# A change to a kernel

A Trainium2 kernel in Tile. Each change is traced through the code before it is run; then its result is given, and at the end why.

## The inputs

From the reference program:

~~~python
D_MODEL = 1024
BATCH = 1
SEQ = 2048
DEPTH = 1
DEC_BATCH = 1
DEC_SEQ = 256
PAST_LEN = 128
HEAD_DIM = D_MODEL // 16
N_HEADS = 8
N_KV_HEADS = 2
GQA_GROUP = N_HEADS // N_KV_HEADS
WINDOW = 128
BLOCK = 128
N_FOURIER_GROUPS = 4
FOURIER_GROUP_WIDTH = D_MODEL // 16
N_MEM = 256
N_MEM_HEADS = 4
ATTN_WIDTH = N_HEADS * HEAD_DIM
KV_WIDTH = N_KV_HEADS * HEAD_DIM
FOURIER_WIDTH = N_FOURIER_GROUPS * FOURIER_GROUP_WIDTH
MEM_WIDTH = N_MEM_HEADS * HEAD_DIM
MIX_WIDTH = ATTN_WIDTH + FOURIER_WIDTH + MEM_WIDTH
IN_WIDTH = ATTN_WIDTH + 2 * KV_WIDTH + FOURIER_WIDTH + MEM_WIDTH
D_FF = 4 * D_MODEL
EPS = 1e-6
NEG_INF = -1e30
kernel_name = "hymba_style_window_gqa_fnet_memory_encoder"
_drawn_inputs = setup_inputs
def setup_inputs(seed: int = 0) -> dict:
    key = jax.random.key(seed)
    ks = jax.random.split(key, 16)
    f32 = jnp.float32
    def gain(k, shape):
        return 1.0 + 0.02 * jax.random.normal(k, shape, f32)
    return {
        'x_prompt': jax.random.normal(ks[0], (BATCH, SEQ, D_MODEL), f32),
        'x_sample': jax.random.normal(ks[1], (DEC_BATCH, DEC_SEQ, D_MODEL), f32),
        'mem_prompt': jax.random.normal(ks[2], (BATCH, N_MEM, D_MODEL), f32),
        'mem_sample': jax.random.normal(ks[3], (DEC_BATCH, N_MEM, D_MODEL), f32),
        'g_mix': gain(ks[4], (DEPTH, D_MODEL)),
        'w_in': jax.random.normal(ks[5], (DEPTH, D_MODEL, IN_WIDTH), f32) * D_MODEL ** -0.5,
        'g_mem': gain(ks[6], (DEPTH, D_MODEL)),
        'w_mem_kv': jax.random.normal(ks[7], (DEPTH, D_MODEL, 2 * MEM_WIDTH), f32) * D_MODEL ** -0.5,
        'sinks': 0.5 * jax.random.normal(ks[8], (DEPTH, N_HEADS), f32),
        'g_grp': gain(ks[9], (DEPTH, MIX_WIDTH)),
        'w_out': jax.random.normal(ks[10], (DEPTH, MIX_WIDTH, D_MODEL), f32) * MIX_WIDTH ** -0.5,
        'g_ffn': gain(ks[11], (DEPTH, D_MODEL)),
        'w_ff1': jax.random.normal(ks[12], (DEPTH, D_MODEL, D_FF), f32) * D_MODEL ** -0.5,
        'w_ff2': jax.random.normal(ks[13], (DEPTH, D_FF, D_MODEL), f32) * D_FF ** -0.5,
        'g_final': gain(ks[14], (D_MODEL,)),
    }
def setup_inputs(seed=0):
    import zlib
    import numpy as np
    out = dict(_drawn_inputs(seed))
    spreads = {}
    factors = {'g_mix': 2.911,
     'g_mem': 4.924,
     'sinks': 36.392,
     'g_grp': 3.672,
     'g_ffn': 3.72,
     'g_final': 8.228}
    for name, (base, spread) in spreads.items():
        noise = np.random.default_rng([zlib.crc32(name.encode()), seed]).standard_normal(out[name].shape)
        drawn = base * np.exp(spread * noise) if base else spread * noise
        out[name] = __import__('jax').numpy.asarray(drawn.astype(out[name].dtype))
    for name, factor in factors.items():
        out[name] = (out[name] * factor).astype(out[name].dtype)
    return out
~~~

## The kernel

This version passes the check below. Parts that the changes do not touch are left out, as marked.

~~~python
from contextlib import ExitStack
import numpy as np
import concourse.bass as bass
import concourse.tile as tile
from concourse import mybir
from concourse._compat import with_exitstack
F32 = mybir.dt.float32
F32R = mybir.dt.float32r
BF16 = mybir.dt.bfloat16
AF = mybir.ActivationFunctionType
ALU = mybir.AluOpType
AX = mybir.AxisListType
PSUM = bass.MemoryType.PSUM
DRAM = bass.MemoryType.DRAM
P = 128
D = 1024
KT = D // P
S0, S1 = 2048, 256
T = S0 + S1
NB0, NB1 = S0 // P, S1 // P
NBLK = NB0 + NB1
NH, NMH, HD = 8, 4, 64
NQ = NH + NMH
INW = 1280
# ... lines 25 to 27 left out
BIG = 1e30
CH = 768
NCH = T // CH
CT = CH // P
# ... lines 32 to 38 left out
def _tables():
    ident = np.eye(P, dtype=np.float32)
# ... lines 41 to 44 left out
    bias = np.where(dist[:, None, :] <= P, slopes[None, :, None] * dist[:, None, :], np.float32(BIG))
    bias = np.ascontiguousarray(bias.astype(np.float32))
# ... lines 47 to 69 left out
def _channel_order():
    lo, mid, hi = [], [], []
# ... lines 72 to 80 left out
def trunk(ctx, tc, x, mem, w_in, w_mem, w_out, w1, w2, g_mix, g_mem, g_grp, g_ffn,
          g_final, sinks, ident_d, bias_d, cdft_d, seq_d, flip_d, y):
    nc = tc.nc
    pe, act, dve, pool, sp = nc.tensor, nc.scalar, nc.vector, nc.gpsimd, nc.sync
    def mm(out, lhsT, rhs, start, stop):
        pe.matmul(out, lhsT, rhs, start=start, stop=stop)
    def hi_of(out, src, scale=1.0):
        act.activation(out, src, AF.Copy, scale=scale)
    def lo_of(out, src, hi, eng=None):
        (eng or dve).tensor_tensor(out=out, in0=src, in1=hi.bitcast(F32), op=ALU.subtract)
    cpool = ctx.enter_context(tc.tile_pool(name="consts", bufs=1))
    dpool = ctx.enter_context(tc.tile_pool(name="scratch", bufs=1, space=DRAM))
    ident = cpool.tile([P, P], F32, name="ident")
# ... lines 94 to 96 left out
    Qd = dpool.tile([NBLK, P, NQ, P], F32R, name="Qd")
    Kd = dpool.tile([P, 2, 2, T], F32R, name="Kd")
    Vd = dpool.tile([NBLK, P, 2, 2, HD], F32R, name="Vd")
    Kmd = dpool.tile([2, P, NMH, 2, 2 * P], F32R, name="Kmd")
    Vmd = dpool.tile([2, P, 2, NMH, 2, HD], F32R, name="Vmd")
    Yd0 = dpool.tile([S0, 2 * P], F32, name="Yd0")
    Yd1 = dpool.tile([S1, 2 * P], F32, name="Yd1")
    X2d = dpool.tile([T, D], F32, name="X2d")
# ... lines 105 to 116 stand in the diff
        def norm_transposed(src, gbc, name):
            xs = []
# ... lines 119 to 125 stand in the diff
                dve.scalar_tensor_tensor(out=xt, in0=xt, scalar=st, in1=gbc, op0=ALU.mult, op1=ALU.mult)
                xs.append(xt)
            hh, hl = [], []
            for kp in range(KT // 2):
                ps = pst.tile([P, 2, 2, P], F32, tag="t", name=f"tp_{name}_{kp}")
                for j in range(2):
                    for i in range(2):
                        k = 2 * kp + j
# ... lines 134 to 142 left out
        def proj_T(ps, wh, wl, hh, hl):
            for k in range(KT):
                mm(ps, wh(k), hh[k], k == 0, False)
                mm(ps, wh(k), hl[k], False, False)
                mm(ps, wl(k), hh[k], False, k == KT - 1)
        def proj_N(ps, wh, wl, hh, hl, i):
            t = slice(i * P, (i + 1) * P)
            for k in range(KT):
                mm(ps, hh[k][:, t], wh(k), k == 0, False)
                mm(ps, hh[k][:, t], wl(k), False, False)
                mm(ps, hl[k][:, t], wh(k), False, k == KT - 1)
# ... lines 154 to 156 left out
        for kq in range(2):
            wm.append([fpool.tile([P, 4, 512], F32R, tag="F8", bufs=5, name=f"wm{c}_{kq}") for c in "hl"])
# ... lines 159 to 173 left out
        for r in range(2):
            if r == 1:
                memT.append(norm_transposed(mem[256:512, :], gmem, "m1"))
            hh, hl = memT[r]
# ... lines 178 to 192 left out
            psv = ps.rearrange("p i (h d) -> p i h d", h=NMH)
# ... lines 194 to 196 left out
        for k in range(KT):
            wh = apool.tile([P, INW], F32R, name=f"winh_{k}")
            wl = apool.tile([P, INW], F32R, name=f"winl_{k}")
            for a, b in ((0, 640), (640, 1280)):
                s = stage4k(f"wins_{k}_{a}")
                sp.dma_start(s[:, 0:b - a], w_in[k * P:(k + 1) * P, a:b])
                hi_of(wh[:, a:b], s[:, 0:b - a])
                lo_of(wl[:, a:b], s[:, 0:b - a], wh[:, a:b])
# ... lines 205 to 226 stand in the diff
                    pg = psg.tile([P, 2, 2, P], F32, tag="g", name=f"pg_{g}")
                    for i in range(2):
                        for m in range(2):
                            t = slice(i * P, (i + 1) * P)
# ... lines 231 to 238 stand in the diff
                    lo_of(kt[:, 1], ps[:, 0], kt[:, 0])
                    for dup in range(2):
                        for kv in range(2):
# ... lines 242 to 248 stand in the diff
                                 vt.rearrange("p b v l d -> p b (v l d)").bitcast(F32))
                else:
                    q = apool.tile([P, 2, 2, 2, P], F32R, tag="Qs", bufs=2, name=f"q_{g}_{mp}")
                    qv = q.rearrange("p b j e t -> p e j b t")
                    pv = ps.rearrange("p j (b t) -> p j b t", b=2)
                    for e in range(2):
                        a = slice(e * HD, (e + 1) * HD)
                        o = slice((1 - e) * HD, (2 - e) * HD)
                        for j in range(2):
                            act.activation(qv[a, e, j], pv[a, j], AF.Copy, scale=-0.125)
                            dve.scalar_tensor_tensor(out=qv[o, e, j], in0=pv[a, j], scalar=-0.125,
                                                     in1=qv[a, e, j].bitcast(F32), op0=ALU.mult, op1=ALU.subtract)
                    h0 = {0: 0, 1: 4, 4: 8}[mp]
                    sp.dma_start(Qd[2 * g:2 * g + 2, :, h0:h0 + 4].rearrange("b p h t -> p b (h t)").bitcast(F32),
                                 q.rearrange("p b j e t -> p b (j e t)").bitcast(F32))
        for g in range(8):
            group(g)
        flip = fpool.tile([P, P], F32, name="flip")
# ... lines 267 to 277 stand in the diff
            seq = fpool.tile([P, 2, 2, P], F32R, tag="seq", bufs=2, name=f"seq_{ti}")
            pool.dma_start(seq, seq_d[ti])
            Mh = fpool.tile([P, 2, 2, P], F32R, tag="Mh", bufs=2, name=f"Mh_{ti}")
            Ml = fpool.tile([P, 2, 2, P], F32R, tag="Ml", bufs=2, name=f"Ml_{ti}")
            po = psg.tile([P, 2, P], F32, tag="g", name=f"po_{ti}")
            if M2 is not None:
                M = M1
                hi_of(Mh, M)
# ... lines 286 to 297 left out
                        mm(po[:, :, cc], seq[:, c, l], mt[:, 0, :, cc], n == 0, n == 2)
            yr = fpool.tile([P, 256], F32, tag="yr", bufs=2, name=f"yr_{ti}")
            qs = fpool.tile([P, 2, 62], F32, tag="qs", bufs=1, name=f"qs_{ti}")
            act.activation(qs, po[:, :, 66:128], AF.Copy)
            sub(yr[:, 0:124].rearrange("p (m c) -> p m c", m=2), po[:, :, 0:62], qs)
            add(yr[:, 132:256].rearrange("p (m c) -> p m c", m=2), po[:, :, 0:62], qs)
            act.activation(yr[:, 124:132].rearrange("p (m c) -> p m c", m=2), po[:, :, 62:66], AF.Copy)
            st = fpool.tile([P, 1], F32, tag="fst", bufs=2, name=f"fst_{ti}")
# ... lines 306 to 330 stand in the diff
        fg = f8("ffg")
        for j in range(1, 4):
            sub(fg[:, j - 1], o[:, j], o[:, 8 - j])
            add(fg[:, j + 2], o[:, j], o[:, 8 - j])
        f = lambda j: fg[:, j - 1]
        gg = lambda j: fg[:, j + 2]
        a = lambda j: ab[:, j]
# ... lines 338 to 347 left out
        p_, q_, pi_, qi_, r_, s_, ri_, si_ = (w[:, i] for i in range(8))
# ... lines 349 to 358 left out
        A, B = slice(0, 66), slice(66, 128)
        def pair(t1, re, ni_pos, ni_neg):
# ... lines 361 to 383 left out
        bneg = fpool.tile([P, 2 * P], F32, name="bneg")
        dve.tensor_scalar(out=bneg, in0=b(2), scalar1=-1.0, scalar2=0.0, op0=ALU.mult, op1=ALU.add)
        pair(2, lin(v[:, 4], C2, b(0), PL), lin(v[:, 5], C2, b(2), PL), lin(v[:, 5], -C2, bneg, PL))
        pair(6, lin(v[:, 4], -C2, b(0), PL), lin(v[:, 5], C2, bneg, PL), lin(v[:, 5], -C2, b(2), PL))
        z1 = fpool.tile([P, 2, 2 * P], F32, tag="M", bufs=2, name="z1")
        add(z1[:, 0], X1[:, 0], X1[:, 1])
        sub(z1[:, 1], X1[:, 0], X1[:, 1])
# ... lines 391 to 434 stand in the diff
            sp.dma_start(km.bitcast(F32), Kmd[r].bitcast(F32))
# ... lines 436 to 559 stand in the diff
                try:
                    next(feed[0])
# ... lines 562 to 625 stand in the diff
            return xs
        def transpose_tile(XT, xs, c, i):
            for g in range(2):
                t = ps_t.tile([P, 4, P], F32, tag="t", name=f"tf_{c}_{i}_{g}")
                for j in range(4):
                    pe.transpose(t[:, j], xs[:, (4 * g + j) * P:(4 * g + j + 1) * P], ident)
                h = XT[0][:, 4 * g:4 * g + 4, i * P:(i + 1) * P]
                l = XT[1][:, 4 * g:4 * g + 4, i * P:(i + 1) * P]
                hi_of(h, t)
# ... lines 635 to 641 stand in the diff
                    yield from transpose_tile(XT, xs, c, i)
            return XT, gen()
        GF = 2
        def ffn1(c, XT, f):
# ... lines 646 to 652 stand in the diff
                ns = slice(n * half, (n + 1) * half)
                for k in range(KT):
                    mm(ps, hv[:, k], XT[0][:, k, ns], k == 0, False)
# ... lines 656 to 665 stand in the diff
            return (hh, hl) + w
        def ffn2(c, acc, j, parts, side):
            for i in range(CT):
                ts_ = slice(i * P, (i + 1) * P)
                for n in range(2):
                    ns = slice(n * 512, (n + 1) * 512)
                    ps = ps_y.tile([P, 512], F32, tag="y", name=f"y_{c}_{j}_{i}_{n}")
                    last = len(parts) - 1
                    for q, (hh, hl, wh, wl) in enumerate(parts):
# ... lines 675 to 694 stand in the diff
            sp.dma_start(y[r0:r0 + P, :], at)
        XT, g = make_xt(0)
# ... lines 697 to 707 stand in the diff
                    ffn2(c, acc, j - 1, prev, side)
                prev = parts
            ffn2(c, acc, NF // GF - 1, prev, side)
            if c + 1 < NCH:
# ... lines 712 to 717 stand in the diff
    v = {n: np.asarray(a) for n, a in inputs.items()}
    order = _channel_order()
    rows = np.concatenate([np.arange(512), 512 + order, np.arange(768, 1024)])
    ident, bias, cdft, seq = _tables()
    feeds = [
        ("x", np.concatenate([v["x_prompt"][0], v["x_sample"][0]], axis=0)),
        ("mem", np.concatenate([v["mem_prompt"][0], v["mem_sample"][0]], axis=0)),
# ... lines 725 to 743 left out
    for name, a in feeds:
        a = np.ascontiguousarray(a)
        arrays[f"in_{name}_dram"] = a
        args.append(nc.dram_tensor(f"in_{name}_dram", a.shape, mybir.dt.from_np(a.dtype), kind="ExternalInput").ap())
# ... lines 748 to 753 left out
~~~

## The check

Each version is built for the chip and then run in the instruction-level simulator with its race detector on. The run must end, and the outputs must be finite and agree with the reference within bounds. A version can fail by a data race, a semaphore race, a deadlock, NaN or inf, wrong values, a read of memory that it has not written, or a refusal by the build. The simulator fills memory that was never written with NaN and refuses most reads of bytes that still belong to an earlier tile. Tile gives a tile its slot at its first write; tiles of one tag take their slots in the order in which the code first writes them, while other ready work may be reordered; a deadlock over slots is found when the kernel is built. The race detector takes semaphore waits and drains, with what follows from them, as order. Queue order serves between TensorE's matmuls and transposes, except in the row-tile case below; on another engine it does not order a compute instruction's write after an earlier compute instruction's read, whatever the distance. It also counts as data races, when nothing orders them, two engines on one PSUM bank and 32-partition quadrant, reads included; two matmuls from different row tiles of one tiling mode into one bank and quadrant; and two Pool instructions in which different Q7 cores both read or both write the same 16 partitions, the cores being counted from each operand's start partition. A wait on an engine's compute instruction covers its earlier compute instructions. Most reads of SBUF or PSUM bytes last written under another tensor's name are refused, padding included.

## Change 1, to the kernel above

~~~diff
--- before.py
+++ after.py
@@ -105,12 +105,16 @@
     def rstd_of(st, width):
         pool.tensor_scalar(out=st, in0=st, scalar1=1.0 / width, scalar2=EPS, op0=ALU.mult, op1=ALU.add)
         pool.tensor_tensor(out=st, in0=st, in1=mhalf[:, 0:1], op=ALU.pow)
-    with ExitStack() as ph:
-        fpool = ph.enter_context(tc.tile_pool(name="four", bufs=1))
-        apool = ph.enter_context(tc.tile_pool(name="inproj", bufs=1))
-        pst = ph.enter_context(tc.tile_pool(name="ps_t", bufs=2, space=PSUM))
-        psm = ph.enter_context(tc.tile_pool(name="ps_m", bufs=4, space=PSUM))
-        psg = ph.enter_context(tc.tile_pool(name="ps_g", bufs=2, space=PSUM))
+    def region(stack, side, name, bufs=1, space=None):
+        kw = {} if space is None else {"space": space}
+        return stack.enter_context(tc.tile_pool(name=name, bufs=bufs, side=side, reuse_waits="tile", **kw))
+    left, right = ExitStack(), ExitStack()
+    if True:
+        fpool = region(left, "left", "four")
+        psg = region(left, "left", "ps_g", 2, PSUM)
+        apool = region(right, "right", "inproj")
+        pst = region(right, "right", "ps_t", 2, PSUM)
+        psm = region(right, "right", "ps_m", 4, PSUM)
         cdft = apool.tile([P, 2, P], F32R, name="cdft")
         def stage4k(name):
             return apool.tile([P, D], F32, tag="x", bufs=4, name=name)
@@ -119,7 +123,7 @@
             for i in range(2):
                 xt = stage4k(f"x_{name}_{i}")
                 sp.dma_start(xt, src[i * P:(i + 1) * P, :])
-                jk = apool.tile([P, D], BF16, tag="junk", bufs=1, name=f"jk_{name}_{i}")
+                jk = apool.tile([P, D], BF16, tag="Ks", bufs=1, name=f"jk_{name}_{i}")
                 st = apool.tile([P, 1], F32, tag="st", bufs=4, name=f"st_{name}_{i}")
                 act.activation(jk, xt, AF.Square, accum_out=st)
                 rstd_of(st, D)
@@ -205,22 +209,28 @@
             win.append((wh, wl))
         def winc(c, lo, hi):
             return lambda k: win[k][c][:, lo:hi]
-        X = [fpool.tile([P, 8, 2 * P], F32, tag="F8", bufs=5, name=f"X{i}") for i in range(2)]
+        def f8(name):
+            return fpool.tile([P, 8, 2 * P], F32, tag="F8", bufs=5, name=name)
+        TT = dve.tensor_tensor
+        def add(o, a, b):
+            TT(out=o, in0=a, in1=b, op=ALU.add)
+        def sub(o, a, b):
+            TT(out=o, in0=a, in1=b, op=ALU.subtract)
+        X = f8("X")
+        fe, fo = f8("fe"), f8("fo")
         X1 = fpool.tile([P, 2, 2 * P], F32, name="X1")
         def group(g):
             hh, hl = norm_transposed(x[g * 256:(g + 1) * 256, :], gmix, f"x{g}")
             cs = slice(g * 256, (g + 1) * 256)
             for mp in (3, 2, 0, 1, 4):
                 ps = psm.tile([P, 2, 256], F32, tag="m", name=f"pj_{g}_{mp}")
-                if mp == 2:
-                    proj_T(ps[:, 0], winc(0, 512, 640), winc(1, 512, 640), hh, hl)
-                    for i in range(2):
-                        proj_N(ps[:, 1, i * P:(i + 1) * P], winc(0, 640, 768), winc(1, 640, 768), hh, hl, i)
-                else:
+                if True:
                     for j in range(2):
                         m = 2 * mp + j
                         proj_T(ps[:, j], winc(0, m * P, (m + 1) * P), winc(1, m * P, (m + 1) * P), hh, hl)
                 if mp == 3:
+                    if g >= 4:
+                        xg = X1 if g == 8 else fpool.tile([P, 2, 2 * P], F32, tag="xg", bufs=1, name=f"xg_{g}")
                     u = [apool.tile([P, 2, 256], F32R, tag=f"u{c}", bufs=1, name=f"u{c}_{g}") for c in "hl"]
                     hi_of(u[0], ps)
                     lo_of(u[1], ps, u[0])
@@ -231,8 +241,12 @@
                             mm(pg[:, i, m], u[0][:, m, t], cdft[:, 0], True, False)
                             mm(pg[:, i, m], u[0][:, m, t], cdft[:, 1], False, False)
                             mm(pg[:, i, m], u[1][:, m, t], cdft[:, 0], False, True)
-                    dst = X[g // 4][:, (g % 4) * 2:(g % 4) * 2 + 2] if g < 8 else X1
+                    dst = X[:, g * 2:g * 2 + 2] if g < 4 else xg
                     act.activation(dst, pg.rearrange("p i m c -> p i (m c)"), AF.Copy)
+                    if 4 <= g < 8:
+                        js = slice(2 * (g - 4), 2 * (g - 4) + 2)
+                        add(fe[:, js], X[:, js], dst)
+                        sub(fo[:, js], X[:, js], dst)
                 elif mp == 2:
                     kt = apool.tile([P, 2, 256], F32R, tag="Ks", bufs=1, name=f"ks_{g}")
                     hi_of(kt[:, 0], ps[:, 0])
@@ -242,7 +256,12 @@
                             sp.dma_start(Kd[dup * HD:(dup + 1) * HD, kv, :, cs].bitcast(F32),
                                          kt[kv * HD:(kv + 1) * HD].bitcast(F32))
                     vt = apool.tile([P, 2, 2, 2, HD], F32R, tag="Vs", bufs=1, name=f"vs_{g}")
-                    psv = ps[:, 1].rearrange("p (i v d) -> p i v d", i=2, v=2)
+                    vT = apool.tile([P, 256], F32, tag="vT", bufs=1, name=f"vT_{g}")
+                    act.activation(vT, ps[:, 1], AF.Copy)
+                    pv = pst.tile([P, 2, P], F32, tag="t", name=f"pv_{g}")
+                    for i in range(2):
+                        pe.transpose(pv[:, i], vT[:, i * P:(i + 1) * P], ident)
+                    psv = pv.rearrange("p i (v d) -> p i v d", v=2)
                     hi_of(vt[:, :, :, 0], psv)
                     lo_of(vt[:, :, :, 1], psv, vt[:, :, :, 0])
                     sp.dma_start(Vd[2 * g:2 * g + 2].rearrange("b p v l d -> p b (v l d)").bitcast(F32),
@@ -267,11 +286,6 @@
         sp.dma_start(flip, flip_d)
         ggf = fpool.tile([P, 256], F32, name="ggf")
         sp.dma_start(ggf, g_grp[512:768].partition_broadcast(P))
-        TT = dve.tensor_tensor
-        def add(o, a, b):
-            TT(out=o, in0=a, in1=b, op=ALU.add)
-        def sub(o, a, b):
-            TT(out=o, in0=a, in1=b, op=ALU.subtract)
         def axpy(o, a, c, b, op):
             dve.scalar_tensor_tensor(out=o, in0=a, scalar=c, in1=b, op0=ALU.mult, op1=op)
         def emit_tile(ti, M1, M2, outs):
@@ -306,25 +320,21 @@
             jk = fpool.tile([P, 256], BF16, tag="fjk", bufs=1, name=f"fjk_{ti}")
             act.activation(jk, yr, AF.Square, accum_out=st)
             rstd_of(st, 256)
-            yn = fpool.tile([P, 256], F32, tag="yn", bufs=3, name=f"yn_{ti}")
+            yn = fpool.tile([P, 256], F32, tag="yn", bufs=2, name=f"yn_{ti}")
             dve.scalar_tensor_tensor(out=yn, in0=yr, scalar=st, in1=ggf, op0=ALU.mult, op1=ALU.mult)
             sp.dma_start(outs[0], yn)
             if len(outs) > 1:
-                ym = fpool.tile([P, 256], F32, tag="yn", bufs=3, name=f"ym_{ti}")
+                ym = fpool.tile([P, 256], F32, tag="yn", bufs=2, name=f"ym_{ti}")
                 for a, b, n in ((0, 132, 124), (124, 124, 8), (132, 0, 124)):
                     dve.scalar_tensor_tensor(out=ym[:, a:a + n], in0=yr[:, b:b + n], scalar=st,
                                              in1=ggf[:, a:a + n], op0=ALU.mult, op1=ALU.mult)
                 pr = psg.tile([P, 256], F32, tag="g", name=f"pr_{ti}")
                 pe.matmul(pr, flip, ym, start=True, stop=True)
-                yf = fpool.tile([P, 256], F32, tag="yn", bufs=3, name=f"yf_{ti}")
+                yf = fpool.tile([P, 256], F32, tag="yn", bufs=2, name=f"yf_{ti}")
                 act.activation(yf, pr, AF.Copy)
                 sp.dma_start(outs[1], yf)
-        def f8(name):
-            return fpool.tile([P, 8, 2 * P], F32, tag="F8", bufs=5, name=name)
-        e, o = f8("fe"), f8("fo")
-        add(e, X[0], X[1])
-        sub(o, X[0], X[1])
         group(8)
+        e, o = fe, fo
         ab = f8("fab")
         add(ab[:, 0:4], e[:, 0:4], e[:, 4:8])
         sub(ab[:, 4:8], e[:, 0:4], e[:, 4:8])
@@ -391,44 +401,38 @@
         Yv1 = Yd1.rearrange("(t r) c -> r t c", r=2)
         for t1 in range(2):
             emit_tile(9 + t1, z1[:, t1], None, [Yv1[t1]])
-    with ExitStack() as ph:
-        bp = ph.enter_context(tc.tile_pool(name="mix", bufs=1))
-        ps_s = ph.enter_context(tc.tile_pool(name="ps_s", bufs=2, space=PSUM))
-        ps_t = ph.enter_context(tc.tile_pool(name="ps_tt", bufs=2, space=PSUM))
-        ps_o = ph.enter_context(tc.tile_pool(name="ps_o", bufs=2, space=PSUM))
-        ps_p = ph.enter_context(tc.tile_pool(name="ps_p", bufs=2, space=PSUM))
-        bias = bp.tile([P, NH, 3 * P], F32, name="bias")
-        sp.dma_start(bias, bias_d)
+    right.close()
+    if True:
+        bp = region(right, "right", "mix")
+        ps_s = region(right, "right", "ps_s", 2, PSUM)
+        ps_t = region(right, "right", "ps_tt", 2, PSUM)
+        ps_o = region(right, "right", "ps_o", 2, PSUM)
+        bias = bp.tile([P, NH, 3 * P], BF16, name="bias")
+        pool.dma_start(bias, bias_d)
         nsink = bp.tile([P, NH], F32, name="nsink")
         sp.dma_start(nsink, sinks.partition_broadcast(P))
         dve.tensor_scalar(out=nsink, in0=nsink, scalar1=-1.0, scalar2=0.0, op0=ALU.mult, op1=ALU.add)
-        ggrp = bp.tile([P, D], F32, name="ggrp")
-        sp.dma_start(ggrp, g_grp.partition_broadcast(P))
-        so = []
-        for h in range(NH):
-            s = bp.tile([P, 386], F32, name=f"so{h}")
-            dve.tensor_copy(s[:, 0:1], nsink[:, h:h + 1])
-            dve.tensor_copy(s[:, 385:386], nsink[:, h:h + 1])
-            so.append(s)
-        def load_block(b):
-            first, last = b in (0, NB0), b in (NB0 - 1, NBLK - 1)
-            k0 = b if first else b - 1
-            nk = 3 - first - last
-            q = bp.tile([P, NQ, P], F32R, tag="q", bufs=2, name=f"qb_{b}")
-            sp.dma_start(q.bitcast(F32), Qd[b].bitcast(F32))
-            kk = bp.tile([P, 2, 2, 3 * P], F32R, tag="kk", bufs=2, name=f"kb_{b}")
-            sp.dma_start(kk[:, :, :, 0:nk * P].bitcast(F32), Kd[:, :, :, k0 * P:(k0 + nk) * P].bitcast(F32))
-            vv = bp.tile([P, 3, 2, 2, HD], F32R, tag="vv", bufs=2, name=f"vb_{b}")
-            sp.dma_start(vv[:, 0:nk].rearrange("p b v l d -> p b (v l d)").bitcast(F32),
-                         Vd[k0:k0 + nk].rearrange("b p v l d -> p b (v l d)").bitcast(F32))
-            yt = bp.tile([P, D], F32, tag="y", bufs=2, name=f"y_{b}")
-            r = b >= NB0
-            src = Yd1[(b - NB0) * P:(b - NB0 + 1) * P] if r else Yd0[b * P:(b + 1) * P]
-            sp.dma_start(yt[:, 512:768], src)
-            xt = bp.tile([P, D], F32, tag="xr", bufs=3, name=f"xr_{b}")
-            sp.dma_start(xt, x[b * P:(b + 1) * P, :])
-            stt = bp.tile([P, 32], F32, tag="stats", bufs=3, name=f"stats_{b}")
-            return dict(b=b, c0=P if first else 0, nk=nk, q=q, k=kk, v=vv, y=yt, x=xt, st=stt)
+        def load_pair(b0):
+            r = b0 >= NB0
+            first = b0 in (0, NB0)
+            last = b0 + 2 in (NB0, NBLK)
+            ka, kz = b0 - (not first), b0 + 2 + (not last)
+            nk = kz - ka
+            kk = bp.tile([P, 2, 2, 4 * P], F32R, tag="kk", bufs=2, name=f"kb_{b0}")
+            sp.dma_start(kk[:, :, :, 0:nk * P].bitcast(F32), Kd[:, :, :, ka * P:kz * P].bitcast(F32))
+            vv = bp.tile([P, 4, 2, 2, HD], F32R, tag="vv", bufs=2, name=f"vb_{b0}")
+            pair = []
+            for b in (b0, b0 + 1):
+                q = bp.tile([P, NQ, P], F32R, tag="q", bufs=3, name=f"qb_{b}")
+                sp.dma_start(q.bitcast(F32), Qd[b].bitcast(F32))
+                if b == b0:
+                    sp.dma_start(vv[:, 0:nk].rearrange("p b v l d -> p b (v l d)").bitcast(F32),
+                                 Vd[ka:kz].rearrange("b p v l d -> p b (v l d)").bitcast(F32))
+                lo = max(b - 1, ka)
+                hi = min(b + 2, kz)
+                stt = bp.tile([P, 40], F32, tag="stats", bufs=4, name=f"stats_{b}")
+                pair.append(dict(b=b, r=r, j0=lo - ka, nk=hi - lo, c0=(lo - b + 1) * P, q=q, k=kk, v=vv, st=stt))
+            return pair
         memkv = {}
         def load_mem(r):
             km = bp.tile([P, NMH, 2, 2 * P], F32R, tag="km", bufs=1, name=f"km_{r}")
@@ -436,124 +440,178 @@
             vm = bp.tile([P, 2, NMH, 2, HD], F32R, tag="vm", bufs=1, name=f"vm_{r}")
             sp.dma_start(vm.bitcast(F32), Vmd[r].bitcast(F32))
             memkv[r] = (km, vm)
-        wo = []
-        def load_wo(k):
-            wh = bp.tile([P, D], F32R, name=f"woh_{k}")
-            wl = bp.tile([P, D], F32R, name=f"wol_{k}")
-            s = bp.tile([P, D], F32, tag="xr", bufs=3, name=f"wos_{k}")
-            sp.dma_start(s, w_out[k * P:(k + 1) * P, :])
-            hi_of(wh, s)
-            lo_of(wl, s, wh, pool)
-            wo.append((wh, wl))
-        def stage_a(B, u):
+        def ptile(name):
+            return bp.tile([P, 512], F32, tag="p", bufs=4, name=name)
+        def a_win(B, u):
+            b, st, n, c0 = B["b"], B["st"], B["nk"] * P, B["c0"]
+            s = ps_s.tile([P, 3 * P], F32, tag="s", name=f"s_{b}_{u}")
+            ks = slice(B["j0"] * P, B["j0"] * P + n)
+            for l in range(2):
+                mm(s[:, 0:n], B["q"][:, u], B["k"][:, u // 4, l, ks], l == 0, l == 1)
+            p = ptile(f"p_{b}_{u}")
+            dve.tensor_tensor_reduce(out=p[:, 0:n], in0=s[:, 0:n], in1=bias[:, u, c0:c0 + n],
+                                     scale=1.0, scalar=nsink[:, u:u + 1], op0=ALU.add, op1=ALU.min,
+                                     accum_out=st[:, u:u + 1])
+            act.activation(p[:, 0:n], p[:, 0:n], AF.Exp, bias=st[:, u:u + 1], scale=-1.0,
+                           accum_out=st[:, 12 + u:13 + u])
+            return p
+        def a_mem(pair, h):
+            b0 = pair[0]["b"]
+            km, _ = memkv[pair[0]["r"]]
+            s = ps_s.tile([P, 2, 256], F32, tag="s", name=f"sm_{b0}_{h}")
+            p = ptile(f"pm_{b0}_{h}")
+            for i, B in enumerate(pair):
+                for l in range(2):
+                    mm(s[:, i], B["q"][:, NH + h], km[:, h, l], l == 0, l == 1)
+            for i, B in enumerate(pair):
+                st, o = B["st"], NH + h
+                dve.tensor_reduce(out=st[:, o:o + 1], in_=s[:, i], axis=AX.X, op=ALU.min)
+                act.activation(p[:, i * 256:(i + 1) * 256], s[:, i], AF.Exp, bias=st[:, o:o + 1], scale=-1.0,
+                               accum_out=st[:, 12 + o:13 + o])
+            return p
+        def b_win(B, u, p):
+            b, nk = B["b"], B["nk"]
+            t = ps_t.tile([P, 4, P], F32, tag="t", name=f"t_{b}_{u}")
+            for j in range(nk):
+                pe.transpose(t[:, j], p[:, j * P:(j + 1) * P], ident)
+            if u % 4 == 0:
+                B["pt", u // 4] = [bp.tile([P, 3, 4, P], F32R, tag=f"pt{c}", bufs=2, name=f"pt{c}_{b}_{u}") for c in "hl"]
+            h, l = (x[:, 0:nk, u % 4] for x in B["pt", u // 4])
+            hi_of(h, t[:, 0:nk])
+            lo_of(l, t[:, 0:nk], h)
+        def b_mem(pair, h, p):
+            b0 = pair[0]["b"]
+            t = ps_t.tile([P, 2, 2, P], F32, tag="t", name=f"tm_{b0}_{h}")
+            for j in range(2):
+                for i in range(2):
+                    pe.transpose(t[:, j, i], p[:, i * 256 + j * P:i * 256 + (j + 1) * P], ident)
+            mh = bp.tile([P, 2, 256], F32R, tag="pmh", bufs=2, name=f"pmh_{b0}_{h}")
+            ml = bp.tile([P, 2, 256], F32R, tag="pml", bufs=2, name=f"pml_{b0}_{h}")
+            tv = t.rearrange("p j i t -> p j (i t)")
+            hi_of(mh, tv)
+            lo_of(ml, tv, mh)
+            return mh, ml
+        def evac_o(po, name):
+            ot = bp.tile([P, 4, P], F32, tag="ot", bufs=2, name=name)
+            act.activation(ot, po, AF.Copy)
+            return ot
+        def combine(B, heads, srcs, name):
+            st, yt = B["st"], B["y"]
+            po = ps_o.tile([P, 4, 2, HD], F32, tag="o", name=name)
+            for i, src in enumerate(srcs):
+                pe.transpose(po[:, i].rearrange("p l d -> p (l d)"), src, ident)
+            ol = bp.tile([P, 4, HD], F32, tag="ol", bufs=2, name=f"l{name}")
+            act.activation(ol, po[:, :, 1], AF.Copy)
+            c0 = heads * HD if heads < NH else 768
+            ys = yt[:, c0:c0 + 256].rearrange("p (h d) -> p h d", d=HD)
+            TT(out=ol, in0=po[:, :, 0], in1=ol, op=ALU.add)
+            TT(out=ys, in0=ol, in1=st[:, 12 + heads:16 + heads].unsqueeze(2).to_broadcast([P, 4, HD]), op=ALU.mult)
+        def recip(B, a, n):
+            st = B["st"]
+            dve.reciprocal(out=st[:, 12 + a:12 + a + n], in_=st[:, 12 + a:12 + a + n])
+        def c_win(B, kv):
             b, st = B["b"], B["st"]
-            if u < NH:
-                n = B["nk"] * P
-                s = ps_s.tile([P, 3 * P], F32, tag="s", name=f"s_{b}_{u}")
-                for l in range(2):
-                    mm(s[:, 0:n], B["q"][:, u], B["k"][:, u // 4, l, 0:n], l == 0, l == 1)
-                c0 = B["c0"]
-                dve.tensor_tensor_reduce(out=so[u][:, 1 + c0:1 + c0 + n], in0=s[:, 0:n], in1=bias[:, u, c0:c0 + n],
-                                         scale=1.0, scalar=nsink[:, u:u + 1], op0=ALU.add, op1=ALU.min,
-                                         accum_out=st[:, u:u + 1])
-                p = bp.tile([P, 512], F32, tag="p", bufs=4, name=f"p_{b}_{u}")
-                a = (0, 1 + n) if (c0 == 0 and n < 384) else (1 + c0, 386)
-                act.activation(p[:, a[0]:a[1]], so[u][:, a[0]:a[1]], AF.Exp, bias=st[:, u:u + 1], scale=-1.0,
-                               accum_out=st[:, 12 + u:13 + u])
-                return p[:, 1 + c0:1 + c0 + n]
-            c = u - NH
-            km, _ = memkv[b >= NB0]
-            s = ps_s.tile([P, 2, 256], F32, tag="s", name=f"s_{b}_{u}")
-            for i in range(2):
-                for l in range(2):
-                    mm(s[:, i], B["q"][:, NH + 2 * c + i], km[:, 2 * c + i, l], l == 0, l == 1)
-            o = NH + 2 * c
-            dve.tensor_reduce(out=st[:, o:o + 2], in_=s, axis=AX.X, op=ALU.min)
-            p = bp.tile([P, 512], F32, tag="p", bufs=4, name=f"p_{b}_{u}")
-            for i in range(2):
-                act.activation(p[:, i * 256:(i + 1) * 256], s[:, i], AF.Exp, bias=st[:, o + i:o + i + 1], scale=-1.0,
-                               accum_out=st[:, 12 + o + i:13 + o + i])
-            return p
-        def stage_b(B, u, p):
-            n = p.shape[1]
-            t = ps_t.tile([P, 512], F32, tag="t", name=f"t_{B['b']}_{u}")
-            for j in range(n // P):
-                pe.transpose(t[:, j * P:(j + 1) * P], p[:, j * P:(j + 1) * P], ident)
-            h = bp.tile([P, 512], F32R, tag="pth", bufs=3, name=f"pth_{B['b']}_{u}")
-            l = bp.tile([P, 512], F32R, tag="ptl", bufs=3, name=f"ptl_{B['b']}_{u}")
-            hi_of(h[:, 0:n], t[:, 0:n])
-            lo_of(l[:, 0:n], t[:, 0:n], h[:, 0:n])
-            return h, l
-        def stage_c(B, u, h, l):
+            h, l = B.pop(("pt", kv))
+            po = ps_o.tile([P, 4, P], F32, tag="o", name=f"ot_{b}_{kv}")
+            pf = po.rearrange("p h t -> p (h t)")
+            nk = B["nk"]
+            for j in range(nk):
+                w = B["v"][:, B["j0"] + j, kv].rearrange("p l d -> p (l d)")
+                mm(pf, w, h[:, j].rearrange("p h t -> p (h t)"), j == 0, False)
+                mm(pf, w, l[:, j].rearrange("p h t -> p (h t)"), False, j == nk - 1)
+            ot = evac_o(po, f"ots_{b}_{kv}")
+            es = slice(28 + 4 * kv, 32 + 4 * kv)
+            hs = slice(4 * kv, 4 * kv + 4)
+            sub(st[:, es], st[:, hs], nsink[:, hs])
+            act.activation(st[:, es], st[:, es], AF.Exp)
+            add(st[:, 12 + 4 * kv:16 + 4 * kv], st[:, 12 + 4 * kv:16 + 4 * kv], st[:, es])
+            recip(B, 4 * kv, 4)
+            if kv == 0:
+                ytile(B)
+            return lambda: combine(B, 4 * kv, [ot[:, i] for i in range(4)], f"o_{b}_{kv}")
+        def ytile(B):
+            if "y" in B:
+                return
             b = B["b"]
-            if u == 0:
-                B["o"] = ps_o.tile([P, NH, HD], F32, tag="o", name=f"o_{b}")
-            if u == NH:
-                B["om"] = ps_o.tile([P, NMH, HD], F32, tag="o", name=f"om_{b}")
-            if u < NH:
-                nj = B["nk"]
-                v = lambda j, c: B["v"][:, j, u // 4, c]
-                todo = [(B["o"][:, u], 0, v)]
-            else:
-                nj = 2
-                vm = memkv[b >= NB0][1]
-                todo = []
-                for i in range(2):
-                    hd = 2 * (u - NH) + i
-                    todo.append((B["om"][:, hd], 2 * i, lambda j, c, hd=hd: vm[:, j, hd, c]))
-            for out, j0, v in todo:
-                for j in range(nj):
-                    cs = slice((j0 + j) * P, (j0 + j + 1) * P)
-                    mm(out, h[:, cs], v(j, 0), j == 0, False)
-                    mm(out, h[:, cs], v(j, 1), False, False)
-                    mm(out, l[:, cs], v(j, 0), False, j == nj - 1)
-            if u == NH - 1:
-                finish(B, 0, NH, "o", 0, 512, 24)
-            if u == NH + 1:
-                finish(B, NH, NMH, "om", 768, 256, 25)
-        def finish(B, h0, nh, key, c0, w, si):
-            b, st, yt = B["b"], B["st"], B["y"]
-            dve.reciprocal(out=st[:, 12 + h0:12 + h0 + nh], in_=st[:, 12 + h0:12 + h0 + nh])
-            ys = yt[:, c0:c0 + w]
-            TT(out=ys.rearrange("p (h d) -> p h d", d=HD), in0=B[key],
-               in1=st[:, 12 + h0:12 + h0 + nh].unsqueeze(2).to_broadcast([P, nh, HD]), op=ALU.mult)
-            jk = bp.tile([P, 512], BF16, tag="jk", bufs=1, name=f"jk_{b}_{h0}")
+            B["y"] = bp.tile([P, D], F32, tag="y", bufs=3, name=f"y_{b}")
+            src = Yd1[(b - NB0) * P:(b - NB0 + 1) * P] if B["r"] else Yd0[b * P:(b + 1) * P]
+            sp.dma_start(B["y"][:, 512:768], src)
+        def c_mem(pair, h, mh, ml):
+            b0 = pair[0]["b"]
+            vm = memkv[pair[0]["r"]][1]
+            if h % 2 == 0:
+                pair[0]["mo"] = ps_o.tile([P, 2, 256], F32, tag="o", name=f"otm_{b0}_{h}")
+            po = pair[0]["mo"]
+            for j in range(2):
+                w = vm[:, j, h].rearrange("p l d -> p (l d)")
+                mm(po[:, h % 2], w, mh[:, j], j == 0, False)
+                mm(po[:, h % 2], w, ml[:, j], False, j == 1)
+            if h % 2 == 1:
+                pair[0].setdefault("ot", []).append(evac_o(po.rearrange("p a (b t) -> p (a b) t", b=2), f"otms_{b0}_{h}"))
+            if h < 3:
+                return None
+            ots = pair[0]["ot"]
+            def fin():
+                for i, B in enumerate(pair):
+                    ytile(B)
+                    recip(B, NH, NMH)
+                    combine(B, NH, [ots[g // 2][:, (g % 2) * 2 + i] for g in range(4)], f"om_{B['b']}")
+                    normalise(B, 768, 256, 25)
+            return fin
+        def normalise(B, c0, w, si):
+            b, st = B["b"], B["st"]
+            ys = B["y"][:, c0:c0 + w]
+            jk = bp.tile([P, 512], BF16, tag="ol", bufs=2, name=f"jk_{b}_{si}")
             act.activation(jk[:, 0:w], ys, AF.Square, accum_out=st[:, si:si + 1])
             rstd_of(st[:, si:si + 1], w)
-            dve.scalar_tensor_tensor(out=ys, in0=ys, scalar=st[:, si:si + 1], in1=ggrp[:, c0:c0 + w],
+            dve.scalar_tensor_tensor(out=ys, in0=ys, scalar=st[:, si:si + 1], in1=wctx["g"][:, c0:c0 + w],
                                      op0=ALU.mult, op1=ALU.mult)
         def stage_e(B):
             b = B["b"]
             B["yT"] = []
             for g in range(2):
-                t = ps_t.tile([P, 512], F32, tag="t", name=f"ty_{b}_{g}")
+                t = ps_t.tile([P, 4, P], F32, tag="t", name=f"ty_{b}_{g}")
                 for j in range(4):
-                    pe.transpose(t[:, j * P:(j + 1) * P], B["y"][:, (4 * g + j) * P:(4 * g + j + 1) * P], ident)
-                h = bp.tile([P, 512], F32R, tag="yth", bufs=3, name=f"yth_{b}_{g}")
-                l = bp.tile([P, 512], F32R, tag="ytl", bufs=3, name=f"ytl_{b}_{g}")
+                    pe.transpose(t[:, j], B["y"][:, (4 * g + j) * P:(4 * g + j + 1) * P], ident)
+                h = bp.tile([P, 4, P], F32R, tag="yth", bufs=3, name=f"yth_{b}_{g}")
+                l = bp.tile([P, 4, P], F32R, tag="ytl", bufs=3, name=f"ytl_{b}_{g}")
                 hi_of(h, t)
                 lo_of(l, t, h)
                 B["yT"].append((h, l))
+        wo = []
+        wctx = {}
+        def open_out():
+            left.close()
+            wp = region(left, "left", "wout")
+            wctx["g"] = wp.tile([P, D], F32, name="ggrp")
+            sp.dma_start(wctx["g"], g_grp.partition_broadcast(P))
+            wctx["ps"] = region(left, "left", "ps_p", 2, PSUM)
+            for k in range(KT):
+                wh = wp.tile([P, D], F32R, name=f"woh_{k}")
+                wl = wp.tile([P, D], F32R, name=f"wol_{k}")
+                s = bp.tile([P, D], F32, tag="xr", bufs=2, name=f"wos_{k}")
+                sp.dma_start(s, w_out[k * P:(k + 1) * P, :])
+                hi_of(wh, s)
+                lo_of(wl, s, wh, pool)
+                wo.append((wh, wl))
         def outproj(B):
             b = B["b"]
+            xt = bp.tile([P, D], F32, tag="xr", bufs=2, name=f"xr_{b}")
+            sp.dma_start(xt, x[b * P:(b + 1) * P, :])
             for n in range(2):
-                ps = ps_p.tile([P, 512], F32, tag="p", name=f"op_{b}_{n}")
+                ps = wctx["ps"].tile([P, 512], F32, tag="p", name=f"op_{b}_{n}")
                 ns = slice(n * 512, (n + 1) * 512)
                 for k in range(KT):
                     h, l = B["yT"][k // 4]
-                    cs = slice((k % 4) * P, (k % 4 + 1) * P)
                     wh, wl = wo[k]
-                    mm(ps, h[:, cs], wh[:, ns], k == 0, False)
+                    mm(ps, h[:, k % 4], wh[:, ns], k == 0, False)
                     yield
-                    mm(ps, h[:, cs], wl[:, ns], False, False)
+                    mm(ps, h[:, k % 4], wl[:, ns], False, False)
                     yield
-                    mm(ps, l[:, cs], wh[:, ns], False, k == KT - 1)
+                    mm(ps, l[:, k % 4], wh[:, ns], False, k == KT - 1)
                     yield
-                add(B["x"][:, ns], B["x"][:, ns], ps)
-            sp.dma_start(X2d[b * P:(b + 1) * P, :], B["x"])
-        NU = NH + 2
-        blocks = {}
-        pend_a, pend_b = {}, {}
+                add(xt[:, ns], xt[:, ns], ps)
+            sp.dma_start(X2d[b * P:(b + 1) * P, :], xt)
         feed = []
         def drain(n):
             while n > 0 and feed:
@@ -562,64 +620,87 @@
                     n -= 1
                 except StopIteration:
                     feed.pop(0)
-        order = list(range(NBLK))
-        total = NBLK * NU
+        units = []
+        for b0 in range(0, NBLK, 2):
+            units += [("w", b0, 0, h) for h in range(NH)]
+            units += [("m", b0, 0, h) for h in range(NMH)]
+            units += [("w", b0, 1, h) for h in range(NH)]
+        NU = 2 * NH + NMH
+        pairs = {0: load_pair(0)}
+        load_mem(0)
+        pend_a, pend_b, later = {}, {}, {}
         LA, LB = 2, 3
-        estart = {}
-        for n in range(total + LB + 30):
-            bi, u = divmod(n, NU)
-            if n < total:
-                b = order[bi]
-                if u == 0:
-                    if bi == 0:
-                        load_mem(0)
-                    if b == NB0:
-                        load_mem(1)
-                    if bi == 0:
-                        blocks[b] = load_block(b)
-                        for k in range(KT):
-                            load_wo(k)
-                if u == 2 and bi + 1 < NBLK:
-                    blocks[order[bi + 1]] = load_block(order[bi + 1])
-                pend_a[n] = stage_a(blocks[b], u)
-            if 0 <= n - LA < total:
-                b2, u2 = divmod(n - LA, NU)
-                pend_b[n - LA] = stage_b(blocks[order[b2]], u2, pend_a.pop(n - LA))
-            if 0 <= n - LB < total:
-                b3, u3 = divmod(n - LB, NU)
-                stage_c(blocks[order[b3]], u3, *pend_b.pop(n - LB))
-                if u3 == NU - 1:
-                    estart[n + 2] = order[b3]
-            if n in estart:
-                Bk = blocks[estart.pop(n)]
-                stage_e(Bk)
-                feed.append(outproj(Bk))
-            else:
-                drain(6)
+        def at(n, f):
+            later.setdefault(n, []).append(f)
+        def done(B):
+            normalise(B, 0, 512, 24)
+        def start_out(B):
+            stage_e(B)
+            feed.append(outproj(B))
+        n = 0
+        while n < len(units) + LB or later:
+            if n < len(units):
+                kind, b0, i, h = units[n]
+                if n % NU == 2 and b0 + 2 < NBLK:
+                    pairs[b0 + 2] = load_pair(b0 + 2)
+                if kind == "m" and b0 == NB0 and h == 0:
+                    load_mem(1)
+                pend_a[n] = a_win(pairs[b0][i], h) if kind == "w" else a_mem(pairs[b0], h)
+            m = n - LA
+            if 0 <= m < len(units):
+                kind, b0, i, h = units[m]
+                if kind == "w":
+                    b_win(pairs[b0][i], h, pend_a.pop(m))
+                else:
+                    pend_b[m] = b_mem(pairs[b0], h, pend_a.pop(m))
+            m = n - LB
+            if 0 <= m < len(units):
+                kind, b0, i, h = units[m]
+                if kind == "w" and h % 4 == 3:
+                    B = pairs[b0][i]
+                    at(n + 1, c_win(B, h // 4))
+                    if h == 7:
+                        at(n + 1, lambda B=B: done(B))
+                        if i == 1:
+                            at(n + 3, lambda B=B: start_out(B))
+                if kind == "m":
+                    f = c_mem(pairs[b0], h, *pend_b.pop(m))
+                    if f:
+                        at(n + 1, f)
+                        at(n + 3, lambda B=pairs[b0][0]: start_out(B))
+            for f in later.pop(n, []):
+                f()
+            if n == 10:
+                open_out()
+            drain(6)
+            n += 1
         drain(10 ** 9)
-    with ExitStack() as ph:
-        fp = ph.enter_context(tc.tile_pool(name="ffn", bufs=1))
-        ps_t = ph.enter_context(tc.tile_pool(name="ps_ft", bufs=2, space=PSUM))
-        ps_h = ph.enter_context(tc.tile_pool(name="ps_fh", bufs=4, space=PSUM))
-        ps_y = ph.enter_context(tc.tile_pool(name="ps_fy", bufs=2, space=PSUM))
-        gffn = fp.tile([P, D], F32, name="gffn")
+    right.close()
+    left.close()
+    if True:
+        rp = region(right, "right", "ffn_r")
+        lp = region(left, "left", "ffn_l")
+        ps_t = region(right, "right", "ps_ft", 2, PSUM)
+        ps_h = region(right, "right", "ps_fh", 4, PSUM)
+        ps_y = region(left, "left", "ps_fy", 2, PSUM)
+        gffn = rp.tile([P, D], F32, name="gffn")
         sp.dma_start(gffn, g_ffn.partition_broadcast(P))
-        gfin = fp.tile([P, D], F32, name="gfin")
+        gfin = rp.tile([P, D], F32, name="gfin")
         sp.dma_start(gfin, g_final.partition_broadcast(P))
         def load_w(src, f, nm, tag, bufs):
-            s = fp.tile([P, D], F32, tag="wst", bufs=3, name=f"{nm}s_{f}")
+            s = rp.tile([P, D], F32, tag="wst", bufs=3, name=f"{nm}s_{f}")
             sp.dma_start(s, src[f])
-            h = fp.tile([P, D], F32R, tag=tag + "h", bufs=bufs, name=f"{nm}h_{f}")
-            l = fp.tile([P, D], F32R, tag=tag + "l", bufs=bufs, name=f"{nm}l_{f}")
+            h = (rp if tag == "w1" else lp).tile([P, D], F32R, tag=tag + "h", bufs=bufs, name=f"{nm}h_{f}")
+            l = (rp if tag == "w1" else lp).tile([P, D], F32R, tag=tag + "l", bufs=bufs, name=f"{nm}l_{f}")
             hi_of(h, s)
             lo_of(l, s, h, pool)
             return h, l
         def norm_tile(c, i):
             r0 = c * CH + i * P
-            xs = fp.tile([P, D], F32, tag="xs", bufs=3, name=f"xs_{c}_{i}")
+            xs = rp.tile([P, D], F32, tag="xs", bufs=3, name=f"xs_{c}_{i}")
             sp.dma_start(xs, X2d[r0:r0 + P, :])
-            jk = fp.tile([P, D], BF16, tag="fjk", bufs=1, name=f"fj_{c}_{i}")
-            st = fp.tile([P, 1], F32, tag="fst", bufs=4, name=f"fs_{c}_{i}")
+            jk = rp.tile([P, D], BF16, tag="fjk", bufs=1, name=f"fj_{c}_{i}")
+            st = rp.tile([P, 1], F32, tag="fst", bufs=4, name=f"fs_{c}_{i}")
             act.activation(jk, xs, AF.Square, accum_out=st)
             rstd_of(st, D)
             dve.scalar_tensor_tensor(out=xs, in0=xs, scalar=st, in1=gffn, op0=ALU.mult, op1=ALU.mult)
@@ -635,7 +716,7 @@
                 lo_of(l, t, h)
                 yield
         def make_xt(c):
-            XT = [fp.tile([P, KT, CH], F32R, name=f"XT{q}_{c}", tag=f"XT{q}", bufs=1) for q in "hl"]
+            XT = [rp.tile([P, KT, CH], F32R, name=f"XT{q}_{c}", tag=f"XT{q}", bufs=1) for q in "hl"]
             def gen():
                 for i in range(CT):
                     xs = norm_tile(c, i)
@@ -646,7 +727,7 @@
             h, l = load_w(w1, f, f"w1_{c}", "w1", 2)
             hv = h.rearrange("p (k m) -> p k m", k=KT)
             lv = l.rearrange("p (k m) -> p k m", k=KT)
-            r = fp.tile([P, CH], F32, tag="r", bufs=2, name=f"r_{c}_{f}")
+            r = lp.tile([P, CH], F32, tag="r", bufs=2, name=f"r_{c}_{f}")
             half = CH // 2
             for n in range(2):
                 ps = ps_h.tile([P, half], F32, tag="h", name=f"h_{c}_{f}_{n}")
@@ -656,10 +737,10 @@
                     mm(ps, hv[:, k], XT[1][:, k, ns], False, False)
                     mm(ps, lv[:, k], XT[0][:, k, ns], False, k == KT - 1)
                 act.activation(r[:, ns], ps, AF.Relu)
-            a = fp.tile([P, CH], F32, tag="a", bufs=2, name=f"a_{c}_{f}")
+            a = lp.tile([P, CH], F32, tag="a", bufs=2, name=f"a_{c}_{f}")
             dve.tensor_tensor(out=a, in0=r, in1=r, op=ALU.mult)
-            hh = fp.tile([P, CH], F32R, tag="hh", bufs=4, name=f"hh_{c}_{f}")
-            hl = fp.tile([P, CH], F32R, tag="hl", bufs=4, name=f"hl_{c}_{f}")
+            hh = lp.tile([P, CH], F32R, tag="hh", bufs=4, name=f"hh_{c}_{f}")
+            hl = lp.tile([P, CH], F32R, tag="hl", bufs=4, name=f"hl_{c}_{f}")
             hi_of(hh, a)
             lo_of(hl, a, hh)
             w = load_w(w2, f, f"w2_{c}", "w2", 4)
@@ -675,20 +756,15 @@
                         mm(ps, hh[:, ts_], wh[:, ns], q == 0, False)
                         mm(ps, hh[:, ts_], wl[:, ns], False, False)
                         mm(ps, hl[:, ts_], wh[:, ns], False, q == last)
-                    if j == 0:
-                        dve.tensor_copy(acc[i][:, ns], ps)
-                    else:
-                        add(acc[i][:, ns], acc[i][:, ns], ps)
+                    add(acc[i][:, ns], acc[i][:, ns], ps)
                     if side is not None:
                         next(side, None)
                 if j == NF // GF - 1:
                     final(c, acc[i], i)
         def final(c, at, i):
             r0 = c * CH + i * P
-            xr = fp.tile([P, D], F32, tag="xs", bufs=3, name=f"xf_{c}_{i}")
-            sp.dma_start(xr, X2d[r0:r0 + P, :])
-            add(at, at, xr)
-            st = fp.tile([P, 1], F32, tag="fst", bufs=4, name=f"ff_{c}_{i}")
+            xr = rp.tile([P, D], F32, tag="xs", bufs=3, name=f"xf_{c}_{i}")
+            st = rp.tile([P, 1], F32, tag="fst", bufs=4, name=f"ff_{c}_{i}")
             act.activation(xr, at, AF.Square, accum_out=st)
             rstd_of(st, D)
             dve.scalar_tensor_tensor(out=at, in0=at, scalar=st, in1=gfin, op0=ALU.mult, op1=ALU.mult)
@@ -697,11 +773,15 @@
         for _ in g:
             pass
         for c in range(NCH):
-            acc = [fp.tile([P, D], F32, tag="acc", bufs=8, name=f"acc_{c}_{i}") for i in range(CT)]
+            acc = [lp.tile([P, D], F32, tag="acc", bufs=8, name=f"acc_{c}_{i}") for i in range(CT)]
             prev = None
             side = None
             for j in range(NF // GF):
                 parts = [ffn1(c, XT, j * GF + q) for q in range(GF)]
+                if j == 0:
+                    for i in range(CT):
+                        r0 = c * CH + i * P
+                        sp.dma_start(acc[i], X2d[r0:r0 + P, :])
                 if j == NF // GF - 1 and c + 1 < NCH:
                     XTn, side = make_xt(c + 1)
                 if prev is not None:
@@ -712,6 +792,8 @@
                 for _ in side:
                     pass
                 XT = XTn
+        right.close()
+        left.close()
 def kernel(**inputs):
     import concourse.bacc as _bacc
     from concourse.bass_utils import run_bass_kernel_spmd as _run
~~~

### Trace

1. Hunks in order.
- `region()` opens pools with `side=` and `reuse_waits="tile"`, on two ExitStacks, `left` and `right`.
- `jk` moves to tag "Ks".
- `X` is one F8 tile; `xg` is new, `fe` and `fo` are now made ahead of `group`, and the fold now runs inside `group`.
- For mp 2, V is projected transposed, copied to `vT`, then PE-transposed into `pv`.
- Tag "yn" goes from 3 bufs to 2.
- Attention: bf16 bias, pair loads, sink added as a separate exp, transposed PV product, `combine`, `later` queue, `open_out` at n == 10.
- FFN: pools split by side; `acc` is seeded by a DMA from `X2d`; `final` no longer adds the residual.

2. PSUM banks. Phase 1 has ps_g 2 + ps_t 2 + ps_m 4 = 8. Attention has ps_g 2, later ps_p 2, + ps_s 2 + ps_tt 2 + ps_o 2 = 8. The FFN has 2 + 4 + 2 = 8. `left.close()` in `open_out` precedes `wctx["ps"] = region(left, ...)`, so the total never exceeds 8.

3. Fourier fold. For g<4, `X[:, g * 2:g * 2 + 2]` covers blocks 0 to 7. At g=4, js = 0:2; at g=7, js = 6:8. This gives fe = first half + second half, as before. At g=8 `dst` is X1. F8 has 5 slots: the four `wm` tiles come first, then X takes the fifth; fe and fo are first written at g=4, when the memory projections need only earlier work. X is last read at g=7, before `ab`. `e, o = fe, fo` comes after group 8 and before the first use. Closed.

4. V path. `m = 2 * mp + j` gives 4 and 5: columns 512:640 (K) and 640:768 (V). `ps[:, 1]` holds channel × token. `vT` is fp32 SBUF, the two transposes write `pv` [P,2,P], and `rearrange("p i (v d) -> p i v d", v=2)` matches `vt[:, :, :, 0]`. Dtype and layout are legal. The second `first_mm` in that bank comes after the first group has closed, and the Trainium skill's PSUM page says only bits are cleared, not data.

5. Tags Ks and yn. `jk` is 1024 bf16 = 2 KiB, equal to `kt`; the order jk_0, jk_1, ks_g is sequential and jk is never read. With two "yn" slots, `yn`'s only reader is its store, and `ym` is read by `pr`, whose result `yf` copies. No cycle.

6. Pair indices. b0=0: ka=0, kz=3; b=0 has keys 0–1 and c0=P; b=1 has keys 0–2 and c0=0. b0=2: ka=1, kz=5; b=3 has j0=1, nk=3. b0=14: kz=16; b=15 has j0=1, nk=2, c0=0. b0=16: ka=16, kz=18; b=16 has c0=P, b=17 has c0=0. kk and vv reads stay inside the nk blocks that were written.

7. Softmax. The old code placed nsink in two edge columns. Now the min is seeded with `nsink`, and `sub(st[:, es], st[:, hs], nsink[:, hs])` gives min − nsink ≤ 0; its exp is the sink term. No overflow is possible even with sinks scaled by 36. The stats columns are 0–11, 12–23, 24–25 and 28–35, disjoint in 40. The bias distances up to 128 are integers exact in bf16; the slopes' line is left out, but power-of-two slopes for 8 heads would keep the products exact, and 1e30 merely rounds. The casting load is on `pool`, which the DMA page requires for a cast.

8. Transposed product. `w` is [keys, (l d)] = 128 columns, the moving operand is 4×128 = 512, the output one bank. The result rows are (l d); transposing each head gives [token, l, d], and adding l=0 and l=1 restores V high + V low. `TT(out=ol, in0=po..., in1=ol)` has one PSUM input. For memory heads, `ots[g // 2][:, (g % 2) * 2 + i]` matches `(a b)` with a = h%2, b = block. Each `po[:, h % 2]` group closes before the next starts.

9. Schedule of pair 0. Unit 3 reaches c_win at n=6, combine at 7. Unit 7: c_win at 10, combine and `done` at 11. `open_out` at n=10 sets `wctx["g"]` before `done` reads it. Unit 11: c_mem at 14, `fin` at 15, start_out of block 0 at 17. Unit 19: c_win at 22, combine and done at 23, start_out of block 1 at 25. All parts of `y` (0:512, the Yd load at 512:768, 768:1024) are written before `stage_e`.

10. Does yth/ytl (3 bufs, 2 per block) lock? Outproj yields 48 times; steps 17 to 24 at 6 each give exactly 48, so all block 0 matmuls are written before block 1's `stage_e` at 25. The next start is 37, twelve steps on. Closed.

11. Do the "o" and "ot" tags lock? At step 11 otm_0 and then o_kv1 take slots; otm_2 at 13 follows the evacuation at 12; om_b0 and om_b1 come at 15 after the evacuation at 14. "ot": ot_kv1 at 10 (read at 11), otms at 12 and 14 held until 15, the next at 18. Closed. y has 3 slots: y_3 at step 35 needs y_0, consumed by `stage_e` at 17.

12. Prefetch slots. At n=22, vv_4 takes vv_0's slot, whose last reader is unit 19's c_win in the same step, written afterwards; and q_5 takes q_2's slot, read until a_mem at step 31. In between, block 1's outproj at 25 to 33 needs its `xr` load on the same SP queue, and its add precedes the memory reduces on VectorE. A strictly ordered SP would close a cycle here. But a load without a slot is held while other ready work is reordered, and `xr` has another tag, free of q_5. So the xr load can go ahead; the cycle does not close. This is the residual deadlock risk.

13. Space. Mix: bias 6144, nsink 32, kk 16384, vv 8192, q 18432, stats 640, km 8192, vm 4096, p 8192, pt 24576, pm 8192, ot 4096, ol 2048, y 12288, yth/ytl 12288, xr 8192; sum 141984. The wout region: 17 × 4096 = 69632. Together 211616 against about 212,800 (about 208 KiB); about 1,200 are left for constants, of which ident takes 512. The printed "four" tiles come to about 69.1 KB (F8 40960, seq/Mh/Ml 12288, M 4096, the rest small), also close beneath the limit beside mix. The lines of `lin` and some constants are left out, so this total cannot be completed from the print. In phase 1 the changes cancel: +2048 xg −1024 yn on the left, +1024 vT −2048 junk on the right.

14. FFN. The acc load comes after the first `ffn1` pair and before `ffn2` of j=0, which now always adds; X2 thus enters once. `xr` in `final` is first written by the Square activation and not read. Right about 98 KiB, left about 100 KiB. Reused ExitStacks accept new entries after close; each pool closes after its last written use, and tile-level waits cover the old readers.

15. Forecast. No certain fault follows from the printed lines. The remaining risks are space in the left-out lines and the prefetch slots of step 12. The riskiest new access is `normalise` reading `wctx["g"]`, closed by `if n == 10: open_out()` ahead of `done` at 11. A pass is expected.

Verdict before the run: it passes the check (chance of passing: 75 in 100).

### Result

The version passed the check.

## Why change 1 passed

A near version read memory that it had not written, or went out of bounds:

~~~text
RuntimeError: Attempt to read data for sbuf tensor pth_0_4_4326 (id: 432) accessed memory that's potentially conflicting with
  - winh_2_455 (line 202, id: 59)
~~~

From that version to this one:

~~~diff
--- before.py
+++ after.py
@@ -476,6 +476,6 @@
                 pe.transpose(t[:, j], p[:, j * P:(j + 1) * P], ident)
             if u % 4 == 0:
-                B["pt"] = [bp.tile([P, 3, 4, P], F32R, tag=f"pt{c}", bufs=2, name=f"pt{c}_{b}_{u}") for c in "hl"]
-            h, l = (x[:, 0:nk, u % 4] for x in B["pt"])
+                B["pt", u // 4] = [bp.tile([P, 3, 4, P], F32R, tag=f"pt{c}", bufs=2, name=f"pt{c}_{b}_{u}") for c in "hl"]
+            h, l = (x[:, 0:nk, u % 4] for x in B["pt", u // 4])
             hi_of(h, t[:, 0:nk])
             lo_of(l, t[:, 0:nk], h)
@@ -512,5 +512,5 @@
         def c_win(B, kv):
             b, st = B["b"], B["st"]
-            h, l = B["pt"]
+            h, l = B.pop(("pt", kv))
             po = ps_o.tile([P, 4, P], F32, tag="o", name=f"ot_{b}_{kv}")
             pf = po.rearrange("p h t -> p (h t)")
@@ -757,8 +757,5 @@
                         mm(ps, hh[:, ts_], wl[:, ns], False, False)
                         mm(ps, hl[:, ts_], wh[:, ns], False, q == last)
-                    if j == 0:
-                        dve.tensor_copy(acc[i][:, ns], ps)
-                    else:
-                        add(acc[i][:, ns], acc[i][:, ns], ps)
+                    add(acc[i][:, ns], acc[i][:, ns], ps)
                     if side is not None:
                         next(side, None)
@@ -768,6 +765,4 @@
             r0 = c * CH + i * P
             xr = rp.tile([P, D], F32, tag="xs", bufs=3, name=f"xf_{c}_{i}")
-            sp.dma_start(xr, X2d[r0:r0 + P, :])
-            add(at, at, xr)
             st = rp.tile([P, 1], F32, tag="fst", bufs=4, name=f"ff_{c}_{i}")
             act.activation(xr, at, AF.Square, accum_out=st)
@@ -784,4 +779,8 @@
             for j in range(NF // GF):
                 parts = [ffn1(c, XT, j * GF + q) for q in range(GF)]
+                if j == 0:
+                    for i in range(CT):
+                        r0 = c * CH + i * P
+                        sp.dma_start(acc[i], X2d[r0:r0 + P, :])
                 if j == NF // GF - 1 and c + 1 < NCH:
                     XTn, side = make_xt(c + 1)
~~~

The easiest place to break is the hand-over of the transposed probabilities from `b_win` to `c_win`. With `LA, LB = 2, 3`, step n=6 first runs `b_win` for unit 4 and then `c_win` for unit 3, which finishes heads 0 to 3 of block 0. Unit 4 has `u % 4 == 0`, so it makes the next tile pair before the previous pair is consumed.

In the near version both pairs sat under `B["pt"]`. `c_win` for kv 0 therefore fetched the new pair, in which only head slot 0 was written, while its matmul takes all four: `h[:, j].rearrange("p h t -> p (h t)")`. The message names exactly this tile: `pth_0_4` is c="h", block 0, u=4. Its unwritten bytes still belonged to `winh_2`, a weight of the closed "inproj" pool.

Here `B["pt", u // 4]` keeps the groups apart, and `B.pop(("pt", kv))` takes the finished one, whose four slots units 0 to 3 wrote. `bufs=2` per tag holds both pairs alive. The next pair, for unit 12, comes at n=14, after both `c_win` calls, at n=6 and n=10. The rule, that most reads must fall on bytes written under that tensor's name, comes from the check and the message.

On a chip. No chip run of this version is shown, and a pass in the simulator leaves that open.

The trace in hindsight. Step 12 is wrong in part. Steps 25 to 28 use up block 1's first 24 yields, so its first add is written at step 29, after the reduces of units 28 and 29, and not before the memory reduces as a whole. The matmul of unit 31, the last read of `q_2`, needs only the score slot that unit 29 frees, so the printed lines do not show that a strictly ordered SP would close a cycle. The outcome was reached without the deciding place: step 8 assumes all four heads are in the operand, and steps 9 to 11 trace `y`, yth, "o" and "ot", but no step follows the pt key when `b_win` of unit 4 runs before `c_win` of unit 3. Step 15 names `wctx["g"]` as the riskiest access instead; that ordering does hold, 10 before 11.

Step 7's exact bias products rest on a left-out slopes line, and step 13's space on left-out lines. The pass settles that the build found space and no slot deadlock, and that the bf16 bias stays within the check's bounds.

To carry over. When a skewed pipeline hands tiles over through a dictionary, write out one step where producer and consumer both run, and check that the key cannot be overwritten by the next group before the earlier one is read.
